# A change to a kernel

A Trainium2 kernel in raw Bass. Each change is traced through the code before it is run; then its result is given, and at the end why.

## The inputs

From the reference program:

~~~python
D_MODEL = 1024
BATCH = 1
SEQ = 1024
DEPTH = 2
DEC_BATCH = 8
DEC_SEQ = 4
PAST_LEN = 1024
PAGE_SIZE = 128
N_MIXERS = 2
EXPAND = 2
BRANCH_W = EXPAND * D_MODEL
CONV_WIDTH = 31
HEAD_DIM = 64
VAL_DIM = 2 * HEAD_DIM
N_HEADS = BRANCH_W // VAL_DIM
N_KV_HEADS = N_HEADS // 4
GROUP = N_HEADS // N_KV_HEADS
Q_W = N_HEADS * 2 * HEAD_DIM
KV_W = N_KV_HEADS * 2 * HEAD_DIM
ROT_DIM = HEAD_DIM // 4
ROPE_THETA = 500000.0
BLOCK_Q = 128
RMS_EPS = 1e-6
LN_EPS = 1e-5
SCALE = HEAD_DIM ** -0.5
N_CONV_LAYERS = (DEPTH + N_MIXERS - 1) // N_MIXERS
N_ATTN_LAYERS = DEPTH // N_MIXERS
kernel_name = 'hybrid_conformer_conv_diff_attn_step'
_drawn_inputs = setup_inputs
def setup_inputs(seed: int = 0) -> dict:
    key = jax.random.key(seed)
    ks = jax.random.split(key, 24)
    f32 = jnp.float32
    nrm = lambda k, shape, s: s * jax.random.normal(k, shape, f32)
    n_pages = PAST_LEN // PAGE_SIZE
    n_phys = (DEC_BATCH * n_pages * 5) // 4
    page_table = jax.random.permutation(ks[5], n_phys)[:DEC_BATCH * n_pages]
    page_table = page_table.reshape(DEC_BATCH, n_pages).astype(jnp.int32)
    return {
        'x_prompt': nrm(ks[0], (BATCH, SEQ, D_MODEL), 1.0),
        'x_sample': nrm(ks[1], (DEC_BATCH, DEC_SEQ, D_MODEL), 1.0),
        'state_conv': nrm(ks[2], (N_CONV_LAYERS, DEC_BATCH, CONV_WIDTH - 1, BRANCH_W), 0.5),
        'cache_k': nrm(ks[3], (N_ATTN_LAYERS, n_phys, PAGE_SIZE, N_KV_HEADS, 2 * HEAD_DIM), 1.0),
        'cache_v': nrm(ks[4], (N_ATTN_LAYERS, n_phys, PAGE_SIZE, N_KV_HEADS, VAL_DIM), 1.0),
        'page_table': page_table,
        'norm_g': 1.0 + nrm(ks[6], (DEPTH, D_MODEL), 0.02),
        'final_norm_g': 1.0 + nrm(ks[7], (D_MODEL,), 0.02),
        'conv_w_in': nrm(ks[8], (N_CONV_LAYERS, D_MODEL, 3 * BRANCH_W), D_MODEL ** -0.5),
        'conv_dw_w': nrm(ks[9], (N_CONV_LAYERS, CONV_WIDTH, BRANCH_W), CONV_WIDTH ** -0.5),
        'conv_dw_b': nrm(ks[10], (N_CONV_LAYERS, BRANCH_W), 0.01),
        'conv_ln_g': 1.0 + nrm(ks[11], (N_CONV_LAYERS, BRANCH_W), 0.02),
        'conv_ln_b': nrm(ks[12], (N_CONV_LAYERS, BRANCH_W), 0.01),
        'conv_w_out': nrm(ks[13], (N_CONV_LAYERS, BRANCH_W, D_MODEL), BRANCH_W ** -0.5),
        'attn_w_in': nrm(ks[14], (N_ATTN_LAYERS, D_MODEL, Q_W + 2 * KV_W + BRANCH_W), D_MODEL ** -0.5),
        'attn_lambda_q1': nrm(ks[15], (N_ATTN_LAYERS, HEAD_DIM), 0.1),
        'attn_lambda_k1': nrm(ks[16], (N_ATTN_LAYERS, HEAD_DIM), 0.1),
        'attn_lambda_q2': nrm(ks[17], (N_ATTN_LAYERS, HEAD_DIM), 0.1),
        'attn_lambda_k2': nrm(ks[18], (N_ATTN_LAYERS, HEAD_DIM), 0.1),
        'attn_subln_g': 1.0 + nrm(ks[19], (N_ATTN_LAYERS, VAL_DIM), 0.02),
        'attn_w_out': nrm(ks[20], (N_ATTN_LAYERS, BRANCH_W, D_MODEL), BRANCH_W ** -0.5),
    }
def setup_inputs(seed=0):
    import zlib
    import numpy as np
    out = dict(_drawn_inputs(seed))
    spreads = {}
    factors = {'final_norm_g': 2.861,
     'conv_dw_b': 6.337,
     'conv_ln_g': 5.872,
     'conv_ln_b': 8.0,
     'attn_lambda_q1': 2.691,
     'attn_lambda_k1': 3.695,
     'attn_lambda_q2': 2.873,
     'attn_lambda_k2': 5.814,
     'attn_subln_g': 8.0}
    for name, (base, spread) in spreads.items():
        noise = np.random.default_rng([zlib.crc32(name.encode()), seed]).standard_normal(out[name].shape)
        drawn = base * np.exp(spread * noise) if base else spread * noise
        out[name] = __import__('jax').numpy.asarray(drawn.astype(out[name].dtype))
    for name, factor in factors.items():
        out[name] = (out[name] * factor).astype(out[name].dtype)
    return out
~~~

## The kernel

This version passes the check below. Parts that the changes do not touch are left out, as marked.

~~~python
from contextlib import ExitStack
import math
import numpy as np
import concourse.bass as bass
from concourse import mybir
F32 = mybir.dt.float32
F32R = mybir.dt.float32r
BF16 = mybir.dt.bfloat16
I32 = mybir.dt.int32
ALU = mybir.AluOpType
ACT = mybir.ActivationFunctionType
AX = mybir.AxisListType
P = 128
D = 1024
KD = D // P
NP_TOK, NB, NT = 1024, 8, 4
NS_TOK = NB * NT
T = NP_TOK + NS_TOK
CH = T // 3
E = 2048
JT = E // P
# ... lines 22 to 24 left out
NG, GH = 4, 4
# ... lines 26 to 30 left out
QT = NP_TOK // P
# ... lines 32 to 56 left out
        self.sem, self.n, self.off = sem, 0, 0
# ... lines 58 to 69 left out
    half = ROT // 2
# ... lines 71 to 89 left out
def build(nc, a, o):
    ctx = ExitStack()
    with ctx:
        def sem(name):
            return ctx.enter_context(nc.semaphore(name))
        base = (nc.sbuf_base + 31) // 32 * 32
        cursor = [base]
        def place(name, shape, dt=F32, at=None):
            size = (int(np.prod(shape[1:])) * 4 + 31) // 32 * 32
            if at is None:
                at = cursor
            t = nc.alloc_sbuf_tensor_at(name, list(shape), dt, offset=at[0])
            at[0] += size
            return t
# ... lines 104 to 114 left out
        eps_rms, eps_ln, neglam, subg, rowcoef = (misc[:, i:i + 1] for i in range(5))
# ... lines 116 to 122 left out
        def slot(n):
            return [slots0 + n * SLOT]
        ps = nc.alloc_psum_tensor("ps", [P, 8, 512], F32)
# ... lines 126 to 141 left out
        gate_d = [scratch("gate0", [JT, P, T]), scratch("gate1", [JT, P, T])]
        q_d = scratch("q_rot", [JT, P, T])
# ... lines 144 to 161 left out
        def make_hi(act, n, s, turn, reused=True, used=None):
# ... lines 163 to 165 left out
            act.activation(whi[s][:, :, :], raw[s][:, :, :], ACT.Copy).then_inc(w_hi, 1)
        def make_lo(pool, n, s):
            pool.wait_ge(w_hi, n + 1)
            pool.tensor_tensor(wlo[s][:, :, :], raw[s][:, :, :], whi[s][:, :, :].bitcast(F32),
                               ALU.subtract).then_inc(w_lo, 1)
        def make_hi_ahead(act, n, d, turn):
            act.wait_ge(raw_in[d], turn * 16)
            act.activation(whi2[d][:, :, :], raw[d][:, :, :], ACT.Copy).then_inc(w_hi, 1)
        def make_lo_ahead(pool, n, d):
            pool.wait_ge(w_hi, n + 1)
            pool.tensor_tensor(wlo2[d][:, :, :], raw[d][:, :, :], whi2[d][:, :, :].bitcast(F32),
                               ALU.subtract).then_inc(w_lo, 1)
# ... lines 178 to 193 left out
        def column_sums(pe, src, bank, start=True, stop=True, col=0):
# ... lines 195 to 200 left out
        def spread(pe, cols9, bank, p0=P - NS_TOK):
# ... lines 202 to 235 left out
        def norm_add(pool, nm, k, first):
            pool.wait_ge(nm.sq_ready, nm.t - KD + k + 1)
            if first:
                pool.tensor_scalar(ssum[:, :], sq[:, :], 1.0, 1.0, ALU.mult, ALU.mult).then_inc(nm.sum_ready, 1)
# ... lines 240 to 258 left out
        def lo_part(engine, nm, k):
            engine.wait_ge(nm.hi_ready, nm.t + k + 1)
            engine.tensor_tensor(Hlo[:, k, :], nm.nh[k % 4][:, :], Hhi[:, k, :].bitcast(F32),
                                 ALU.subtract).then_inc(nm.lo(k)[0], 1)
        def norm_dve(dve, nm, gcol):
            for k in range(KD):
# ... lines 265 to 267 left out
                dve.scalar_tensor_tensor(out=nm.nh[k % 4][:, :], in0=Y[:, k, :], scalar=cols[:, gcol + k:gcol + k + 1],
                                         in1=spread_out(3), op0=ALU.mult, op1=ALU.mult).then_inc(nm.h_ready, 1)
# ... lines 270 to 273 left out
        def norm_act(act, nm):
            for k in range(KD):
                act.wait_ge(nm.h_ready, nm.t + k + 1)
                act.activation(Hhi[:, k, :], nm.nh[k % 4][:, :], ACT.Copy).then_inc(nm.hi_ready, 1)
# ... lines 278 to 293 left out
        at = slot(46)
# ... lines 295 to 300 left out
        at = slot(32)
# ... lines 302 to 373 left out
        def setup_act(act):
# ... lines 375 to 388 left out
            act.activation(cols[:, :], ps[:, 6, 0:N_COLS], ACT.Copy).then_inc(cols_ready, 1)
        def taps_act(act):
            act.wait_ge(dw_turned, 1)
            act.activation(dww[:, :, :], ps[:, 7, 0:JT * TAPS].rearrange("p (j k) -> p j k", j=JT),
                           ACT.Copy).then_inc(dw_ready, 1)
# ... lines 394 to 420 left out
        def lambda_dve(dve):
# ... lines 422 to 443 left out
            dve.scalar_tensor_tensor(out=rowcoef, in0=cc[:, 1:2], scalar=neglam, in1=cc[:, 0:1],
                                     op0=ALU.mult, op1=ALU.add).then_inc(dve_step.sem, dve_step.up())
# ... lines 446 to 461 left out
        at = slot(47)
# ... lines 463 to 468 left out
        at = [slot(32)[0] + 29952]
# ... lines 470 to 558 left out
        def out_proj_sp(sp, op, n0, w, res, nxt, loaded=0):
# ... lines 560 to 592 left out
        with nc.Block() as block:
            @block.sync
            def _(sp):
# ... lines 596 to 598 left out
                def spill(g):
                    sp.wait_ge(sg_done, g + 1)
                    sp.dma_start(gate_d[0][g], sg[:, :]).then_inc(sg_out, 16)
                def load_gate(j):
                    sp.wait_ge(sg_out, 16 * (j + 1))
                    sp.dma_start(sgl[j % 4][:, :], gate_d[0][j]).then_inc(sgl_in[j % 4], 16)
# ... lines 605 to 701 left out
            def _(act):
# ... lines 703 to 715 left out
                n_done = [0]
# ... lines 717 to 730 left out
                def sample_window(j):
# ... lines 732 to 735 left out
                    act.activation(win[:, :, PAD:WIN], U[j % 2][:, PAD + NP_TOK:PAD + T].rearrange(
                        "p (b t) -> p b t", b=NB), ACT.Copy).then_inc(win_ready, 1)
                    act.activation(us[j % 2][:, 526:527], U[j % 2][:, PAD + NP_TOK - 1:PAD + NP_TOK], ACT.Copy)
                    act.activation(tails[:, j, :], U[j % 2][:, NP_TOK:PAD + T], ACT.Copy).then_inc(tails_ready, 1)
# ... lines 740 to 755 left out
                def copy_a(j):
# ... lines 757 to 760 left out
                    act.activation(acc_a[:, :], acc[0], ACT.Copy).then_inc(a_copied, 1)
# ... lines 762 to 776 left out
                act.activation(lsmp[:, :], ps[:, 0, CH:CH + 2 * NS_TOK], ACT.Copy).then_inc(ln_act, 1)
# ... lines 778 to 792 left out
                def gated_hi(j):
                    act.wait_ge(p_ready, j + 1)
                    act.activation(Ghi[:, j, :], tt[j % 5][:, :], ACT.Copy).then_inc(ghi_ready, 1)
# ... lines 796 to 808 left out
            def _(pool):
# ... lines 810 to 812 left out
                n_done = [0]
# ... lines 814 to 847 left out
            def _(dve):
# ... lines 849 to 866 left out
                def gated(j):
# ... lines 868 to 872 left out
                    dve.tensor_tensor(chunks(U[j % 2][:, PAD:PAD + T]), pset(n % 2), chunks(sigb[:, :]),
                                      ALU.mult).then_inc(u_done, 1)
# ... lines 875 to 881 left out
                def tap_a(j, i):
# ... lines 883 to 888 left out
                    else:
                        dve.wait_ge(a_tap, NE * j + i)
                        dve.scalar_tensor_tensor(out=acc[0][:, 0:n], in0=uk, scalar=wk, in1=acc[0][:, 0:n],
                                                 op0=ALU.mult, op1=ALU.add).then_inc(a_tap, 1)
                def tap_b(j, i):
                    uk, wk = U[j % 2][:, 1 + 2 * i:1 + 2 * i + 2 * HALF - 1:2], dww[:, j, 2 * i + 1:2 * i + 2]
                    if i == 0:
                        dve.wait_ge(conv_out, 2 * j)
                        dve.tensor_scalar(acc[1], uk, wk, None, ALU.mult).then_inc(b_tap, 1)
                    else:
                        dve.wait_ge(b_tap, NO * j + i)
                        dve.scalar_tensor_tensor(out=acc[1], in0=uk, scalar=wk, in1=acc[1],
                                                 op0=ALU.mult, op1=ALU.add).then_inc(b_tap, 1)
# ... lines 902 to 913 left out
                def sample_products(j):
# ... lines 915 to 917 left out
                    dve.tensor_tensor(smp[:, :, :, :].rearrange("p b t k -> p (b t) k"), windows,
                                      w_j.to_broadcast([P, NS_TOK, TAPS]), ALU.mult).then_inc(samples, 1)
# ... lines 920 to 964 left out
                dve.tensor_scalar(lmean[:, :], ps[:, 6, 0:NXT], 1.0 / E, None, ALU.mult).then_inc(ln_dve, 1)
                dve.wait_ge(ln_dve, 1)
                dve.tensor_tensor(lroot[:, :], lmean[:, :], lmean[:, :], ALU.mult).then_inc(ln_dve, 1)
                dve.wait_ge(ln_dve, 2)
                dve.scalar_tensor_tensor(out=lroot[:, :], in0=ps[:, 6, 16:16 + NXT], scalar=1.0 / E, in1=lroot[:, :],
                                         op0=ALU.mult, op1=ALU.subtract).then_inc(ln_dve, 1)
# ... lines 971 to 975 left out
                dve.tensor_tensor(lmean[:, :], lmean[:, :], lroot[:, :], ALU.mult).then_inc(ln_dve, 1)
                dve.wait_ge(ln_act, ACT_SAMPLES)
                csmp = C[:, :, NP_TOK:T]
                dve.tensor_tensor(csmp, csmp, lsmp[:, 0:NS_TOK].rearrange("p (o n) -> p o n", o=1).to_broadcast(
                    [P, JT, NS_TOK]), ALU.mult).then_inc(ln_dve, 1)
                dve.wait_ge(ln_dve, DVE_SCALED)
                dve.tensor_tensor(csmp, csmp, lsmp[:, NS_TOK:2 * NS_TOK].rearrange("p (o n) -> p o n", o=1).to_broadcast(
                    [P, JT, NS_TOK]), ALU.subtract).then_inc(ln_dve, 1)
                spread_ps = ps[:, 6:8, :].rearrange("p b n -> p (b n)")
                dve.wait_ge(ln_pe, PE_RSTD)
                for j in range(JT):
                    dve.tensor_tensor(C[:, j, 0:NP_TOK], C[:, j, 0:NP_TOK], spread_ps, ALU.mult).then_inc(c_scaled, 1)
                dve.wait_ge(ln_pe, PE_SHIFT)
                def shifted(j):
                    dve.tensor_tensor(C[:, j, 0:NP_TOK], C[:, j, 0:NP_TOK], spread_ps, ALU.subtract).then_inc(z_ready, 1)
                def gate(j):
                    dve.wait_ge(silu_ready, j + 1)
                    dve.wait_ge(sgl_in[j % 4], 16 * (j // 4 + 1))
                    dve.tensor_tensor(tt[j % 5][:, :], tt[j % 5][:, :], sgl[j % 4][:, :], ALU.mult).then_inc(p_ready, 1)
# ... lines 995 to 1010 left out
        at = slot(26)
# ... lines 1012 to 1029 left out
        def spill_gate(sp, i, s):
            sp.wait_ge(sga_done, 2 * i + s + 1)
            sp.dma_start(gate_d[1][2 * i + s], sga[s][:, :]).then_inc(sga_out[s], 16)
# ... lines 1033 to 1041 left out
        def turn_rows_last(pe, v):
# ... lines 1043 to 1050 left out
            pe.transpose(ps[0:NS_TOK, 6, 0:P], qs[s][:, NP_TOK:T], ident).then_inc(rows_turned, 1)
        def rows_evac(act, v, last=False):
# ... lines 1053 to 1055 left out
            for part in range(3):
                act.wait_ge(rows_turned, 3 * (v - JT) + part + 1)
                if part < 2:
                    act.activation(rows[s][:, 4 * part:4 * part + 4, :],
                                   ps[:, 6 + part, :].rearrange("p (t e) -> p t e", t=4), ACT.Copy
                                   ).then_inc(rows_ready, 1)
                else:
                    b = 6 if last else 3 * (1 - s) + 1
                    act.activation(rows[s][0:NS_TOK, QT, :], ps[0:NS_TOK, b, 0:P], ACT.Copy
                                   ).then_inc(rows_ready, 1)
        OG = place("OG", [P, JT, T], F32, slot(16))
        kraw = place("kraw", [P, NP_TOK], F32, slot(32))
        vraw = place("vraw", [P, QT, P], F32, slot(33))
        khi = place("khi", [P, NP_TOK], F32R, slot(34))
# ... lines 1070 to 1078 stand in the diff
        p1_at, wide_at = [at[0]], slot(44)
        at = slot(0)
        aThi = [place("aThi0", [P, 4, 512], F32R, at), place("aThi1", [P, 8, 512], F32R, at)]
# ... lines 1082 to 1086 left out
        stats = place("stats", [P, GH * QT, 20], F32, at)
        p1 = [place("p1_0", [P, 5 * P], F32, p1_at), place("p1_1", [P, 6 * P], F32, wide_at),
              place("p1_2", [P, NP_TOK], F32, [raw_at[0]]), place("p1_3", [P, NP_TOK], F32, [raw_at[1]])]
        p0_at = [p1_at, wide_at, at, at, at, at, at, slot(46)]
        p0 = [place(f"p0_{i}", [P, (i + 1) * P], F32, p0_at[i]) for i in range(QT)]
# ... lines 1092 to 1116 stand in the diff
                keys = slice(512 * part, 512 * part + 512)
                act.activation(khi[:, keys], kraw[:, keys], ACT.Copy).then_inc(kvhi_ready, 1)
        def k_lo(dve, g, part):
            keys = slice(512 * part, 512 * part + 512)
            dve.wait_ge(kvhi_ready, 3 * g + part + 1)
            dve.tensor_tensor(klo[:, keys], kraw[:, keys], khi[:, keys].bitcast(F32), ALU.subtract).then_inc(k_ready, 1)
# ... lines 1123 to 1129 stand in the diff
            def _(sp):
                sp.dma_start(cos[:, :], a["c_cos"]).then_inc(consts_in, 16)
                sp.dma_start(sin[:, :], a["c_sin"]).then_inc(consts_in, 16)
                def store_q(j, s):
                    sp.wait_ge(qr_ready, j + 1)
                    sp.dma_start(q_d[j], qr[s][:, :]).then_inc(qr_out[s], 16)
# ... lines 1136 to 1145 left out
                with sp.Fori(1, JT // 2) as i:
# ... lines 1147 to 1163 left out
                def gate(i, last):
                    for s in range(2):
                        if not last:
# ... lines 1167 to 1173 left out
                with sp.Fori(1, JT // 2 - 1) as i:
                    gate(i, False)
                for s in range(2):
# ... lines 1177 to 1184 stand in the diff
                    sp.wait_ge(sga_out[s], 16 * JT // 2)
                sp.wait_ge(res_out[1], 16)
            @block.tensor
            def _(pe):
# ... lines 1189 to 1191 left out
                with pe.Fori(1, JT // 2) as i:
# ... lines 1193 to 1196 left out
                def turn_rows(v):
# ... lines 1198 to 1211 left out
                    pe.transpose(ps[0:NS_TOK, b, 0:P], src[:, NP_TOK:T], ident).then_inc(rows_turned, 1)
# ... lines 1213 to 1224 left out
                with pe.Fori(1, JT // 2) as i:
# ... lines 1226 to 1230 left out
            def _(act):
                def copy_out(u, s, turn, first=False, scale=1.0):
# ... lines 1233 to 1236 left out
                    act.activation(chunks(qs[s][:, :]), pset(s), ACT.Copy, scale=scale).then_inc(qs_ready, 1)
# ... lines 1238 to 1244 left out
                for u in range(JT, NQK):
# ... lines 1246 to 1251 left out
                    act.activation(chunks(qs[s][:, :]), pset(s), ACT.Copy).then_inc(qs_ready, 1)
# ... lines 1253 to 1270 left out
            def _(pool):
                norm_pool(pool, norms[1])
                pool.wait_ge(consts_in, 48)
                def rot(u, s, first=False):
# ... lines 1275 to 1278 left out
                    pool.tensor_tensor(qc[s][:, :], qs[s][:, :], cos[:, :], ALU.mult).then_inc(qc_ready, 1)
                rot(0, 0, True)
                rot(1, 1, True)
                with pool.Fori(1, JT // 2) as i:
# ... lines 1283 to 1286 left out
                with pool.Fori(NR // 2, (NQK + JT) // 2) as i:
# ... lines 1288 to 1291 left out
            def _(dve):
# ... lines 1293 to 1296 left out
                def rot(u, s, out_turn):
                    dve.wait_ge(swap_in[s], out_turn * 4 + 64)
                    dve.tensor_tensor(rsn[s][:, :], qw[s][:, :], sin[:, :], ALU.mult).then_inc(rs_ready, 1)
# ... lines 1300 to 1303 left out
                with dve.Fori(0, JT // 2) as i:
# ... lines 1305 to 1315 left out
        def page_number(sp, b, page):
            return sp.value_load(ptab[0:1, bass.ds(b * PAGES + page, 1)], min_val=0, max_val=n_phys - 1)
        def load_keys(sp, b, s, free=None):
            for page in range(PAGES):
# ... lines 1320 to 1322 left out
                sp.dma_start(kpage[s][:, page, :], a["cache_k"][0][bass.ds(n, 1)].rearrange(
                    "o p g e -> (o p) (g e)")).then_inc(keys_in[s], 16)
        NX = GH * QT
        LAG = 6
        UNITS = 12
# ... lines 1328 to 1334 stand in the diff
        N_NM, N_RUN, N_E, N_SA, N_ES, N_SB, N_S, N_LAM, N_T0, N_R1, N_U = 0, 4, 6, 7, 10, 11, 14, 15, 16, 17, 19
        S_STEP = 4
        def due(y, top, steps):
            return [(j, steps[y - UNITS * j]) for j in range(min(y, top - 1) // UNITS + 1) if y - UNITS * j in steps]
# ... lines 1339 to 1363 left out
            return 2 * x + wides(x)
        with nc.Block() as block:
# ... lines 1366 to 1372 stand in the diff
                        if j == 0 and not last:
                            sp.wait_ge(k_ready, 2 * g + 2)
                            load_k(sp, g + 1)
# ... lines 1376 to 1383 stand in the diff
                sp.wait_ge(lam_in, 80)
                load_keys(sp, 0, 0, free=(s_done, 2 * NU * NG))
            @block.tensor
            def _(pe):
                def scores(g, x, n):
# ... lines 1389 to 1392 left out
                    if i == 0:
                        pe.wait_ge(qlo_ready, GH * g + j + 1)
# ... lines 1395 to 1398 left out
                    for m, (ql, kr) in enumerate(((qhi, khi), (qhi, klo), (qlo, khi))):
# ... lines 1400 to 1409 left out
                def turn(g, y):
# ... lines 1411 to 1413 left out
                    if tg >= 2:
                        pe.wait_ge(lo_done, NU * g + tg - 1)
# ... lines 1416 to 1418 left out
                    mm.then_inc(tg_done, 1)
                def values(g, j, half, blocks):
                    nb = 4 + 4 * half
                    if blocks[0] == 0:
                        if half == 0:
                            pe.wait_ge(v_ready, g + j // GH + 1)
                        pe.wait_ge(lo_done, NU * g + UNITS * j + (4 if half == 0 else UNITS - 1))
                        if j >= 1:
                            pe.wait_ge(ssq_done, 2 * (GH * g + j - 1) + half + 1)
                    if half == 1 and blocks[0] == 4:
                        pe.wait_ge(lo_done, NU * g + UNITS * j + UNITS)
# ... lines 1430 to 1433 left out
                                           start=b == 0 and n == 0, stop=b == nb - 1 and n == 2)
                    if blocks[-1] == nb - 1:
# ... lines 1436 to 1441 stand in the diff
                    mm.then_inc(n_done, 1)
                def step(g, y, top):
                    late = y % NU == 0
                    if y < top and not late:
                        scores(g, *tile_of(y))
                    if 0 <= y - LAG < top:
                        turn(g, y - LAG)
                    for h, part in due(y, top, VALUES):
                        values(g, h, *part)
                    if y < top and late:
                        scores(g, *tile_of(y))
                    for h, half in due(y, top, TOTALS):
# ... lines 1454 to 1457 left out
                with pe.Fori(0, NG - 1) as g:
                    for y in range(PRE, NU + PRE):
                        step(g, y, 2 * NU)
                for y in range(PRE, NU + TAIL):
                    step(NG - 1, y, NU)
# ... lines 1463 to 1472 stand in the diff
                    act.wait_ge(s_done, 2 * NU * g - 2 * (1 - part))
                    act.activation(khi[:, keys], kraw[:, keys], ACT.Copy).then_inc(kvhi_ready, 1)
                def v_hi(g):
                    act.wait_ge(vraw_in, 16 * (g + 1))
                    act.wait_ge(pv_done, 2 * GH * g)
                    act.activation(vhi[:, :, :], vraw[:, :, :], ACT.Copy).then_inc(kvhi_ready, 1)
                def exp(g, x, n, c):
                    if n == 0:
                        act.wait_ge(mx_done, 2 * NU * g + 2 * unit_of(x, n) + c + 1)
                    else:
                        act.wait_ge(run_done, 4 * GH * g + wides(x) + 1)
                    if n == 0 and c == 0 and x >= QT:
                        act.wait_ge(tg_done, NU * g + tgroups(x - QT)[-1][0] + 1)
# ... lines 1486 to 1496 left out
                def hi(g, y):
# ... lines 1498 to 1501 left out
                    if j >= 1 and i % 4 == 0 and n == 0:
                        act.wait_ge(pv_done, 2 * (GH * g + j - 1) + half + 1)
                    act.wait_ge(tg_done, NU * g + tg + 1)
                    act.activation(aThi[half][:, b0:b0 + nb, (i % 4) * P:(i % 4 + 1) * P],
                                   ps[:, 4 + tg % 2, 0:nb * P].rearrange("p (b n) -> p b n", b=nb),
                                   ACT.Copy).then_inc(hi_done, 1)
# ... lines 1508 to 1515 stand in the diff
                    act.activation(ssq[:, bass.ds(QT * (GH * g + j) + 4 * half, 4)], ps[:, 6 + half, 0:4], ACT.Copy
                                   ).then_inc(ssq_done, 1)
                def step(g, y, top):
                    j = y // UNITS
                    if y in (NU - 1, NU) and top > NU:
                        k_hi(g + 1, y - NU + 1)
                    if 0 <= y - LAG < top:
                        hi(g, y - LAG)
                    if y < top:
# ... lines 1525 to 1529 left out
                    if y % NU == NEW_VALUES and y < top:
                        v_hi(g + y // NU)
                    if y % UNITS == NEXT_Q and UNITS * (j + 1) < top:
                        q_hi(g, j + 1)
                    for h, half in due(y, top, OUTPUTS):
                        output(g, h, half)
                    for h, half in due(y, top, SUMS):
                        sums(g, h, half)
                act.activation(identb[:, :], ident, ACT.Copy).then_inc(consts_r, 1)
                act.activation(causalb[:, :], causal, ACT.Copy).then_inc(consts_r, 1)
                for y in range(PRE):
                    step(0, y, NU)
                with act.Fori(0, NG - 1) as g:
# ... lines 1543 to 1547 left out
            def _(dve):
# ... lines 1549 to 1563 left out
                def coefficients(g, x):
# ... lines 1565 to 1567 left out
                    if wide:
                        dve.wait_ge(weight_done, 8 * GH * g + 2 * wides(x) + 2)
                        step_up(dve.tensor_reduce(stat(x, N_ES, 2, 2), stat_pairs(x, N_E), AX.X, ALU.mult))
# ... lines 1571 to 1573 left out
                    dve.tensor_reduce(stat(x, N_T0), stat(x, N_S, 2), AX.X, ALU.mult).then_inc(rc_done, 1)
                    dve.reciprocal(stat(x, N_R1), stat(x, N_S + S_STEP)).then_inc(rc_done, 1)
                    if wide:
                        dve.wait_ge(rc_done, 20 * GH * g + coefs(x) + 1)
                        dve.tensor_reduce(stat(x, N_U), stat(x, N_E + 2, 2, N_T0 - N_E - 2), AX.X, ALU.mult
                                          ).then_inc(rc_done, 1)
                    if i == QT - 1:
                        s0 = stats[:, QT * (j % GH):QT * (j % GH) + QT, N_S]
                        dve.tensor_tensor(sumsq[:, bass.ds(QT * (GH * g + j), QT)], s0, s0, ALU.mult)
                def lo(g, y):
# ... lines 1584 to 1587 left out
                    dve.wait_ge(hi_done, NU * g + tg + 1)
                    cs = slice((i % 4) * P, (i % 4 + 1) * P)
                    dve.tensor_tensor(aTlo[half][:, b0:b0 + nb, cs],
# ... lines 1591 to 1596 stand in the diff
                    if y < top:
                        maxes(g, *tile_of(y))
                    if y == NU and top > NU:
                        k_lo(dve, g + 1, 1)
                    if 0 <= y - 1 < top and is_last(y - 1):
# ... lines 1602 to 1607 stand in the diff
                    dve_step.enter(g, 0, 2 * 4 * GH)
                    for y in range(PRE, NU + PRE):
# ... lines 1610 to 1614 left out
            def _(pool):
                def v_lo(g):
                    pool.wait_ge(kvhi_ready, 3 * g + 3)
                    pool.tensor_tensor(vlo[:, :, :], vraw[:, :, :], vhi[:, :, :].bitcast(F32), ALU.subtract
                                       ).then_inc(v_ready, 1)
                def join(g, x):
                    w, last = P * (x % QT + 1), 512 * (parts(x) - 1)
                    a, b = p0[x % QT], p1[x % 4]
                    pool.wait_ge(rc_done, 20 * GH * g + coefs(x + 1))
                    pool.sem_inc(p1_begun, 1)
                    if last:
                        pool.tensor_scalar(b[:, 0:512], b[:, 0:512], stat(x, N_U), stat(x, N_R1),
                                           ALU.mult, ALU.mult).then_inc(pn_done, 1)
                        pool.tensor_scalar(a[:, 0:512], a[:, 0:512], stat(x, N_E), 1.0,
                                           ALU.mult, ALU.mult).then_inc(pn_done, 1)
                    pool.tensor_scalar(b[:, last:w], b[:, last:w], stat(x, N_T0), stat(x, N_R1),
                                       ALU.mult, ALU.mult).then_inc(pn_done, 1)
                    pool.wait_ge(pn_done, 16 * GH * g + x + 1 + 2 * wides(x + 1))
                    pool.tensor_tensor(a[:, 0:w], a[:, 0:w], b[:, 0:w], ALU.add).then_inc(comb_done, 1)
                def step(g, y, top):
                    j = y // UNITS
                    if y < top and is_last(y):
                        join(g, tile_of(y)[0])
                    if y % UNITS == NEXT_Q and UNITS * (j + 1) < top:
                        q_lo(pool, g, j + 1)
                    if y % NU == NEW_VALUES and y < top:
# ... lines 1641 to 1643 left out
                with pool.Fori(0, NG - 1) as g:
# ... lines 1645 to 1648 left out
        at = slot(0)
        kpage.append(place("kpage1", [P, PAGES, NG * VD], F32, at))
        vpage = [place(f"vpage{s}", [P, PAGES, NG * VD], F32, at) for s in range(2)]
        od = place("o_dec", [2 * NG * GH * NT, NG * VD], F32, at)
        sel = place("sel_dec", [P, NG * GH * NT], F32, at)
# ... lines 1654 to 1658 left out
        at = slot(32)
        kT = [place(f"kT{g}", [P, PAST], F32, at if g < 2 else [raw_at[g - 2]]) for g in range(NG)]
        pd = place("p_dec", [P, PAST + NT], F32, at)
        aTd = place("aT_dec", [P, PAGES, NG * GH * NT], F32, at)
        aTn = place("aT_new", [NT, NG * GH * NT], F32, at)
        qsT = place("q_samples", [P, JT, NS_TOK], F32, at)
        knew = place("k_new", [P, NG, NS_TOK], F32, at)
        vnew = [place(f"v_new{s}", [NT, NG * VD], F32, at) for s in range(2)]
        Qz = place("Qz", [P, NG, P], F32, at)
# ... lines 1668 to 1679 stand in the diff
        values_in = [sem("values_in0"), sem("values_in1")]
        qz_zero, qz_ready, kt_turned, kev_act, kev_dve, ds_done = (sem(x) for x in (
# ... lines 1682 to 1687 left out
        with nc.Block() as block:
            @block.sync
            def _(sp):
                def load_values(b, s, free=None):
                    for page in range(PAGES):
                        n = page_number(sp, b, page)
                        if page == 0 and free is not None:
                            sp.wait_ge(*free)
                        sp.dma_start(vpage[s][:, page, :], a["cache_v"][0][bass.ds(n, 1)].rearrange(
# ... lines 1697 to 1709 stand in the diff
                with sp.Fori(0, NB // 2 - 1) as i:
# ... lines 1711 to 1723 stand in the diff
                    for half in range(2):
                        f = 2 * g + half
# ... lines 1726 to 1732 left out
                def score(b):
# ... lines 1734 to 1739 left out
                    for g in range(NG):
                        mm = pe.matmul(ps[:, 2, 0:NT], Qz[:, g, :], knew[:, g, bass.ds(NT * b, NT)],
# ... lines 1742 to 1751 left out
                def scores(b, s, i, before=None, last=None):
                    pe.wait_ge(keys_in[s], 16 * PAGES * (i + 1))
                    for g in range(NG):
# ... lines 1755 to 1757 left out
                        if g == JOIN_AFTER and before is not None:
                            if last is not None:
                                choose(last)
                            pe.wait_ge(og_scaled, 4 * b + 1)
# ... lines 1762 to 1771 left out
                def spread_root(b, part):
                    pe.wait_ge(rcol_ready, b + 1)
                    pe.wait_ge(og_scaled, 4 * b + part)
# ... lines 1775 to 1811 left out
                pe.wait_ge(og_scaled, 4 * NB)
# ... lines 1813 to 1818 left out
            def _(act):
                def keys_out(b, g):
                    act.wait_ge(kt_turned, 2 * NG * b + 2 * g + 1)
                    act.wait_ge(ds_done, b)
                    act.activation(kT[g][:, 0:512], ps[:, 3 + (2 * g) % 3, :], ACT.Copy).then_inc(kev_act, 1)
# ... lines 1824 to 1833 left out
                def values_out(b):
                    act.wait_ge(dpv_done, b + 1)
                    act.activation(od[:, :], ps[:, 7, :], ACT.Copy).then_inc(od_ready, 1)
                def chosen_out(b):
                    act.wait_ge(sel_done, b + 1)
                    act.activation(OG[:, :, bass.ds(NP_TOK + NT * b, NT)],
                                   ps[:, 7, 0:64].rearrange("p (h t) -> p h t", t=NT), ACT.Copy).then_inc(do_ready, 1)
# ... lines 1841 to 1850 left out
                def roots(b):
                    act.wait_ge(spread_ready, 4 * b)
                    act.activation(rcol[:, :], ssq[:, bass.ds(2 * QT * b, 2 * QT)], ACT.Copy).then_inc(rcol_ready, 1)
# ... lines 1854 to 1875 left out
                with act.Fori(1, NB - 1) as b:
                    sequence(b, last=b - 1)
# ... lines 1878 to 1882 left out
                act.activation(dsq[:, :].rearrange("p (h n) -> p h n", h=JT), OG[:, :, NP_TOK:T], ACT.Square
# ... lines 1884 to 1887 left out
            def _(dve):
                dve.memset(Qz[:, :, :], 0.0).then_inc(qz_zero, 1)
                dve.scalar_tensor_tensor(out=ssq[:, :], in0=sumsq[:, :], scalar=RMS_EPS * VD, in1=ssq[:, :],
                                         op0=ALU.mult, op1=ALU.add).then_inc(root_step, 1)
# ... lines 1892 to 1910 left out
                def divide(b):
# ... lines 1912 to 1917 left out
                    dve.tensor_tensor(st6[:, 7:8], st6[:, 6:7], rowcoef, ALU.mult
                                      ).then_inc(dve_step.sem, dve_step.up())
                    dve.wait_ge(dve_step.sem, dve_step.now())
                    dve.tensor_scalar(zc[:, :], rowsel, st6[:, 7:8], None, ALU.mult).then_inc(zc_ready, 1)
# ... lines 1922 to 1924 left out
                    dve.tensor_copy(aTn[:, :], ps[0:NT, 7, 64:128]).then_inc(at_ready, 1)
                def scale(b, part):
# ... lines 1927 to 1934 stand in the diff
                        if g == 0:
                            scale(b, 0)
# ... lines 1937 to 1944 left out
                with dve.Fori(0, NB - 1) as b:
# ... lines 1946 to 1949 left out
                og = OG[:, :, NP_TOK:T]
# ... lines 1951 to 1954 left out
                dve.scalar_tensor_tensor(out=og, in0=og, scalar=subg, in1=d3, op0=ALU.mult, op1=ALU.mult
                                         ).then_inc(smp_step, 1)
                dve.wait_ge(smp_step, 5)
# ... lines 1958 to 1970 stand in the diff
        ohi_ready, y_turned, yo_act, yo_pool, yo_dve, gfin_in, y_out = (sem(x) for x in (
            "ohi_ready", "y_turned", "yo_act", "yo_pool", "yo_dve", "gfin_in", "y_out"))
        def y_banks(t):
            return 2 * ((t + 1) % 4)
        def o_lo(engine, j, done):
            engine.wait_ge(ohi_ready, j + 1)
            og, hi = (x[:, bass.ds(j, 1), :].rearrange("p o n -> p (o n)") for x in (OG, Ghi))
            engine.tensor_tensor(Glo[:, bass.ds(j, 1), :].rearrange("p o n -> p (o n)"), og, hi.bitcast(F32),
                                 ALU.subtract).then_inc(done, 1)
        with nc.Block() as block:
# ... lines 1981 to 2014 left out
            def _(act):
                for half in range(2):
                    with act.Fori(KD * half, KD * half + KD) as j:
                        act.activation(Ghi[:, bass.ds(j, 1), :].rearrange("p o n -> p (o n)"),
                                       OG[:, bass.ds(j, 1), :].rearrange("p o n -> p (o n)"), ACT.Copy
# ... lines 2020 to 2031 left out
            def _(dve):
# ... lines 2033 to 2040 left out
                for t in range(NXT):
                    dve.wait_ge(y_turned, t + 1)
                    dve.scalar_tensor_tensor(out=yo[t][:, 0:512], in0=ps[:, y_banks(t), :], scalar=ncol[:, t:t + 1],
                                             in1=gfin[:, 0:512], op0=ALU.mult, op1=ALU.mult).then_inc(yo_dve, 1)
# ... lines 2045 to 2076 left out
~~~

## The check

Each version is built for the chip and then run in the instruction-level simulator with its race detector on. The run must end, and the outputs must be finite and agree with the reference within bounds. A version can fail by a data race, a semaphore race, a deadlock, NaN or inf, wrong values, a read of memory that it has not written, or a refusal by the build. The simulator fills memory that was never written with NaN and refuses most reads of bytes that still belong to an earlier tile.

## Change 1, to the kernel above

~~~diff
--- before.py
+++ after.py
@@ -1070,9 +1070,10 @@
         klo = place("klo", [P, NP_TOK], F32R, slot(35))
         vhi = place("vhi", [P, QT, P], F32R, slot(36))
         vlo = place("vlo", [P, QT, P], F32R, slot(37))
-        qraw = [place(f"qraw{s}", [P, NP_TOK], F32, slot(38 + s)) for s in range(2)]
+        qraw = place("qraw", [P, NP_TOK], F32, slot(38))
+        gate = place("gate_head", [P, NP_TOK], F32, slot(43))
         qhi = [place(f"qhi{s}", [P, NP_TOK], F32R, slot(40 + s)) for s in range(2)]
-        qlo = [place(f"qlo{s}", [P, NP_TOK], F32R, slot(42 + s)) for s in range(2)]
+        qlo = [place(f"qlo{s}", [P, NP_TOK], F32R, slot(39 + 3 * s)) for s in range(2)]
         at = slot(45)
         ssq = place("ssq", [P, JT * QT], F32, at)
         sumsq = place("exp_sums_sq", [P, JT * QT], F32, at)
@@ -1092,25 +1093,27 @@
         assert at[0] <= slot(16)[0] and slot(46)[0] + 4 * NP_TOK <= 229344
         assert p1_at[0] <= slot(46)[0] and wide_at[0] <= slot(45)[0]
         kraw_in, vraw_in = sem("kraw_in"), sem("vraw_in")
-        qraw_in = [sem("qraw_in0"), sem("qraw_in1")]
+        qraw_in, gate_in = sem("qraw_in"), sem("gate_in")
         consts_r, kvhi_ready, k_ready, v_ready, qhi_ready, qlo_ready = (sem(x) for x in (
             "consts_r", "kvhi_ready", "k_ready", "v_ready", "qhi_ready", "qlo_ready"))
         s_done, mx_done, exp_done, rc_done, pn_done, comb_done = (sem(x) for x in (
             "scores_done", "max_done", "exp_done", "coef_ready", "p1_scaled", "a_ready"))
-        tg_done, hi_done, lo_done, pv_done, oev, n_done, ssq_done, og_done = (sem(x) for x in (
-            "turn_group", "aT_hi", "aT_lo", "pv_done", "o_copied", "osq_total", "ssq_copied", "og_done"))
+        tg_done, hi_done, lo_done, pv_done, oev, n_done, ssq_done, og_gated = (sem(x) for x in (
+            "turn_group", "aT_hi", "aT_lo", "pv_done", "o_copied", "osq_total", "ssq_copied", "og_gated"))
         p1_begun = sem("p1_begun")
         run_done, weight_done = sem("run_max_done"), sem("weight_done")
-        def load_q(sp, h, s):
-            sp.dma_start(qraw[s][:, :], q_d[h][:, 0:NP_TOK]).then_inc(qraw_in[s], 16)
+        def load_q(sp, h):
+            sp.dma_start(qraw[:, :], q_d[h][:, 0:NP_TOK]).then_inc(qraw_in, 16)
+        def load_gate_of(sp, h):
+            sp.dma_start(gate[:, :], gate_d[1][h][:, 0:NP_TOK]).then_inc(gate_in, 16)
         def load_k(sp, g):
             sp.dma_start(kraw[:, :], k_d[g][:, 0:NP_TOK]).then_inc(kraw_in, 16)
         def load_v(sp, g):
             v = o["v_rows_prompt"][0, 0].rearrange("(n p) g e -> p n (g e)", p=P)
             sp.dma_start(vraw[:, :, :], v[:, :, bass.ds(g * VD, VD)]).then_inc(vraw_in, 16)
         def q_hi_first(act):
-            act.wait_ge(qraw_in[0], 16)
-            act.activation(qhi[0][:, :], qraw[0][:, :], ACT.Copy).then_inc(qhi_ready, 1)
+            act.wait_ge(qraw_in, 16)
+            act.activation(qhi[0][:, :], qraw[:, :], ACT.Copy).then_inc(qhi_ready, 1)
         def k_hi_first(act):
             act.wait_ge(kraw_in, 16)
             for part in range(2):
@@ -1123,7 +1126,7 @@
         def q_lo(pool, g, j):
             s = j % 2
             pool.wait_ge(qhi_ready, GH * g + j + 1)
-            pool.tensor_tensor(qlo[s][:, :], qraw[s][:, :], qhi[s][:, :].bitcast(F32), ALU.subtract
+            pool.tensor_tensor(qlo[s][:, :], qraw[:, :], qhi[s][:, :].bitcast(F32), ALU.subtract
                                ).then_inc(qlo_ready, 1)
         with nc.Block() as block:
             @block.sync
@@ -1177,8 +1180,7 @@
                     sp.wait_ge(qr_out[s], 16 * NR // 2)
                     sp.wait_ge(rows_out[s], 32 * NG)
                 load_k(sp, 0)
-                load_q(sp, 0, 0)
-                load_q(sp, 1, 1)
+                load_q(sp, 0)
                 load_v(sp, 0)
                 gate(JT // 2 - 1, True)
                 for s in range(2):
@@ -1328,7 +1330,7 @@
         NU = UNITS * GH
         VALUES = {13: (0, (0,)), 14: (0, (1, 2)), 15: (0, (3,)),
                   18: (1, (0, 1)), 19: (1, (2, 3)), 20: (1, (4, 5)), 21: (1, (6, 7))}
-        OUTPUTS, TOTALS, SUMS = {16: 0, 22: 1}, {19: 0, 25: 1}, {20: 0, 26: 1}
+        OUTPUTS, GATED, TOTALS, SUMS = {16: 0, 22: 1}, {17: 0, 23: 1}, {19: 0, 25: 1}, {20: 0, 26: 1}
         NEW_VALUES, NEXT_Q = 10, 1
         PRE = max(SUMS) - UNITS + 1
         TAIL = PRE
@@ -1366,7 +1368,10 @@
             @block.sync
             def _(sp):
                 sp.wait_ge(qlo_ready, 1)
-                load_q(sp, 2, 0)
+                load_q(sp, 1)
+                load_gate_of(sp, 0)
+                sp.wait_ge(qlo_ready, 2)
+                load_q(sp, 2)
                 def body(g, last=False):
                     for j in range(GH):
                         h = GH * g + j
@@ -1376,8 +1381,11 @@
                             sp.wait_ge(v_ready, g + 1)
                             load_v(sp, g + 1)
                         if j + 3 < GH or not last:
-                            sp.wait_ge(qlo_ready, h + 2)
-                            load_q(sp, h + 3, (j + 3) % 2)
+                            sp.wait_ge(qlo_ready, h + 3)
+                            load_q(sp, h + 3)
+                        if j + 1 < GH or not last:
+                            sp.wait_ge(og_gated, 2 * h + 2)
+                            load_gate_of(sp, h + 1)
                 with sp.Fori(0, NG - 1) as g:
                     body(g)
                 body(NG - 1, last=True)
@@ -1436,6 +1444,7 @@
                         mm.then_inc(pv_done, 1)
                 def total(g, j, half):
                     pe.wait_ge(oev, 2 * (GH * g + j) + half + 1)
+                    pe.wait_ge(og_gated, 2 * (GH * g + j) + half + 1)
                     for q in range(4):
                         mm = pe.matmul(ps[:, 6 + half, q:q + 1], osq[:, q * P:(q + 1) * P], ones[:, 0:1],
                                        start=True, stop=True)
@@ -1463,10 +1472,10 @@
             @block.scalar
             def _(act):
                 def q_hi(g, j):
-                    act.wait_ge(qraw_in[j % 2], 16 * (2 * g + j // 2 + 1))
+                    act.wait_ge(qraw_in, 16 * (GH * g + j + 1))
                     if j >= 2:
                         act.wait_ge(s_done, 2 * NU * g + 2 * UNITS * (j - 1))
-                    act.activation(qhi[j % 2][:, :], qraw[j % 2][:, :], ACT.Copy).then_inc(qhi_ready, 1)
+                    act.activation(qhi[j % 2][:, :], qraw[:, :], ACT.Copy).then_inc(qhi_ready, 1)
                 def k_hi(g, part):
                     keys = slice(512 * part, 512 * part + 512)
                     act.wait_ge(kraw_in, 16 * (g + 1))
@@ -1508,8 +1517,6 @@
                 def output(g, j, half):
                     act.wait_ge(pv_done, 2 * (GH * g + j) + half + 1)
                     act.wait_ge(n_done, 2 * (GH * g + j) + half)
-                    act.activation(OG[:, bass.ds(GH * g + j, 1), 512 * half:512 * half + 512].rearrange(
-                        "p o n -> p (o n)"), ps[:, 6 + half, :], ACT.Copy)
                     act.activation(osq[:, :], ps[:, 6 + half, :], ACT.Square).then_inc(oev, 1)
                 def sums(g, j, half):
                     act.wait_ge(n_done, 2 * (GH * g + j) + half + 1)
@@ -1591,6 +1598,15 @@
                                       ps[:, 4 + tg % 2, 0:nb * P].rearrange("p (b n) -> p b n", b=nb),
                                       aThi[half][:, b0:b0 + nb, cs].bitcast(F32), ALU.subtract
                                       ).then_inc(lo_done, 1)
+                def gated_out(g, j, half):
+                    h = GH * g + j
+                    dve.wait_ge(pv_done, 2 * h + half + 1)
+                    if half == 0:
+                        dve.wait_ge(gate_in, 16 * (h + 1))
+                    dve.scalar_tensor_tensor(
+                        out=OG[:, bass.ds(h, 1), 512 * half:512 * half + 512].rearrange("p o n -> p (o n)"),
+                        in0=gate[:, 512 * half:512 * half + 512], scalar=subg, in1=ps[:, 6 + half, :],
+                        op0=ALU.mult, op1=ALU.mult).then_inc(og_gated, 1)
                 def step(g, y, top):
                     if y == NU - 1 and top > NU:
                         k_lo(dve, g + 1, 0)
@@ -1602,6 +1618,8 @@
                         coefficients(g, tile_of(y - 1)[0])
                     if 0 <= y - LAG < top:
                         lo(g, y - LAG)
+                    for h, half in due(y, top, GATED):
+                        gated_out(g, h, half)
                 for y in range(PRE):
                     step(0, y, NU)
                 with dve.Fori(0, NG - 1) as g:
@@ -1668,12 +1686,10 @@
         zc = place("zc", [P, NG * GH * NT], F32, at)
         assert at[0] <= slot(38)[0]
         at = slot(42)
-        sgh = [place(f"sgh{s}", [P, NP_TOK], F32, at) for s in range(2)]
         sgs = place("sg_samples", [P, JT, NS_TOK], F32, at)
         dsq = place("dsq", [P, JT * NS_TOK], F32, at)
         assert at[0] <= slot(45)[0]
         qk_in, og_scaled = sem("qk_in"), sem("og_scaled")
-        sgh_in = [sem("sgh_in0"), sem("sgh_in1")]
         spread_ready, rcol_ready = sem("spread_ready"), sem("rcol_ready")
         od_ready, sel_done = sem("od_ready"), sem("sel_done")
         root_step = sem("root_step")
@@ -1697,13 +1713,9 @@
                             "o p g e -> (o p) (g e)")).then_inc(values_in[s], 16)
                     sp.dma_start(vnew[s][:, :], o["v_rows_sample"][0][bass.ds(b, 1)].rearrange(
                         "o t g e -> (o t) (g e)")).then_inc(values_in[s], 16)
-                def load_gates(h, s):
-                    sp.dma_start(sgh[s][:, :], gate_d[1][h][:, 0:NP_TOK]).then_inc(sgh_in[s], 16)
                 sp.dma_start(qsT[:, :, :], q_d.rearrange("j p n -> p j n")[:, :, NP_TOK:T]).then_inc(qk_in, 16)
                 sp.dma_start(knew[:, :, :], k_d.rearrange("g p n -> p g n")[:, :, NP_TOK:T]).then_inc(qk_in, 16)
                 sp.dma_start(sgs[:, :, :], gate_d[1].rearrange("j p n -> p j n")[:, :, NP_TOK:T]).then_inc(qk_in, 16)
-                for s in range(2):
-                    load_gates(s, s)
                 load_keys(sp, 1, 1)
                 load_values(0, 0)
                 load_values(1, 1)
@@ -1711,13 +1723,7 @@
                     for s in range(2):
                         b = 2 * i + s
                         load_keys(sp, b + 2, s, free=(kt_turned, 2 * NG * (b + 1)))
-                        for t in range(2):
-                            sp.wait_ge(og_done, 2 * b + t + 1)
-                            load_gates(2 * b + 2 + t, t)
                         load_values(b + 2, s, free=(dpv_done, b + 1))
-                for t in range(2):
-                    sp.wait_ge(og_done, JT - 4 + t + 1)
-                    load_gates(JT - 2 + t, t)
             @block.tensor
             def _(pe):
                 def turn_pages(b, s, g):
@@ -1927,8 +1933,7 @@
                     h, c0 = 2 * b + part // 2, 512 * (part % 2)
                     og = OG[:, bass.ds(h, 1), c0:c0 + 512].rearrange("p o n -> p (o n)")
                     dve.wait_ge(spread_ready, 4 * b + part + 1)
-                    dve.scalar_tensor_tensor(out=og, in0=og, scalar=subg, in1=ps[:, 6, :], op0=ALU.mult,
-                                             op1=ALU.mult).then_inc(og_scaled, 1)
+                    dve.tensor_tensor(og, og, ps[:, 6, :], ALU.mult).then_inc(og_scaled, 1)
                 def sequence(b, before=None):
                     for g in range(NG):
                         keys_out(b, g)
@@ -1958,13 +1963,6 @@
                 dve.tensor_tensor(og, og, sgs[:, :, :], ALU.mult).then_inc(smp_step, 1)
             @block.gpsimd
             def _(pool):
-                with pool.Fori(0, JT // 2) as i:
-                    for s in range(2):
-                        h = 2 * i + s
-                        og = OG[:, bass.ds(h, 1), 0:NP_TOK].rearrange("p o n -> p (o n)")
-                        pool.wait_ge(og_scaled, 2 * h + 2)
-                        pool.wait_ge(sgh_in[s], 16 * (i + 1))
-                        pool.tensor_tensor(og, og, sgh[s][:, :], ALU.mult).then_inc(og_done, 1)
                 pool.wait_ge(smp_step, 6)
         yo = [place(f"yo{t}", [P, D], F32, slot(t)) for t in range(NXT)]
         gfin = place("g_final", [P, D], F32, slot(46))
~~~

### Trace

1. The hunks in order.
   - Placement: `qraw` becomes one buffer at slot 38, new `gate` at slot 43, `qlo[0]` at 39, `qlo[1]` at 42; `qhi` stays at 40 and 41.
   - Semaphores: one `qraw_in`, new `gate_in`, `og_gated` in place of `og_done`; `load_q` loses its slot and `load_gate_of` is added.
   - `q_hi_first`, `q_lo`: read the single `qraw`.
   - Projection block, SP: one q load instead of two.
   - Schedule: `GATED = {17: 0, 23: 1}`.
   - Attention SP: new order of q and gate loads.
   - PE `total`: extra wait on `og_gated`.
   - ACT `q_hi`: new count; `output` loses the copy to OG.
   - DVE: `gated_out` is added, reading banks 6 and 7 and `gate` and writing OG.
   - Decode: `sgh`, its loads, the `og_done` waits and the Pool multiply are removed; `sgs` and `dsq` move to the start of slot 42; `scale` becomes a plain multiply.

2. Does the single `qraw` get overwritten early? Head n is loaded after `qlo_ready` n: head 0 free, head 1 after 1, head 2 after 2, then `sp.wait_ge(qlo_ready, h + 3)` before `load_q(sp, h + 3)`. `q_lo` of head n-1 is the last reader and it waits `qhi_ready`, so ACT's read is also over. Closed.

3. Counts on `qraw_in`: `16 * (GH * g + j + 1)`. Head 1 waits 32, head 5 (g=0, j=5) waits 96, head 15 waits 256. Loads: 3 at first plus h = 0..12, which makes 16, or 256. The Trainium skill's DMA page warns that two DMAs in flight on one semaphore can fill each other's count. Here load n is issued only after load n-1 was consumed, so only one is in flight. The same holds for `gate_in`: load h+1 waits `og_gated` 2h+2, which follows the wait on 16(h+1). Gate loads are head 0 plus h = 0..14, again 16.

4. `qlo[0]` now lies in slot 39. Could Pool write it while the projection block still uses slot 39? The old code had SP load `qraw1` there right after the `qr_out` and `rows_out` waits. Pool's write follows `qhi_ready`, which follows `qraw_in`, whose DMA SP issues after those same waits. The chain orders it. Rewriting a `qlo` buffer for head h+2 follows `q_hi`, which waits `s_done` `2 * NU * g + 2 * UNITS * (j - 1)`, so both reads by PE of head h are over. Closed.

5. The early `load_keys(sp, 0, 0, free=(s_done, 2 * NU * NG))` fills `kpage[0]`, whose placement is left out. Its size is 8*512*4 = 16384 bytes. The decode asserts bound one region at slot 38 and start the other at slot 42, which suggests slots 38 to 41. Those now hold `qraw`, `qlo[0]`, `qhi0`, `qhi1`. PE's last scores follow `qlo_ready` 16, so the full `s_done` count covers all four. `gate`, read by DVE after the scores end, is at 43, outside that range. Slot 44 is `wide_at`, and 4096 bytes fit as the old `qlo[1]` did there.

6. Gate data: who writes `gate_d[1][h]`? `spill_gate`, and SP ends the projection block with `sp.wait_ge(sga_out[s], 16 * JT // 2)`. The first `load_gate_of` is in the next block. Slot 43 was written by attention's `qlo[1]` before. The Python name `gate` is also a local function of the projection SP and of an earlier DVE body; both are local scopes, and `load_gate_of` is defined at build level. No clash in printed lines.

7. Are both `gated_out` calls reached for every head? With PRE = 26-12+1 = 15, the Fori covers y = 15..62: local head 0 at 17 and 23, head 1 at 29 and 35, head 3 at 53 and 59. Head 4 would start at 65, outside. The last group needs y up to 59; PE runs to `NU + TAIL` = 63 exclusive. DVE's tail loop is left out, so its bound is not printed; `TAIL` is the shared constant. This remains a small uncertainty.

8. Deadlock? DVE at y=17 waits `pv_done` 2h+1, set by PE at y=15. PE half 0 needs `lo_done` 12j+4, met by DVE earlier. Half 1 is finished by PE at y=21 and needs `lo_done` 12j+12, whose `lo` runs at y=11+6=17, ahead of `gated_out` in that step. DVE waits for half 1 at y=23. PE's `total` at 19 and 25 needs `og_gated` from 17 and 23. No cycle.

9. SP order for h: `qlo_ready` h+3 comes about y=12h+13, then `og_gated` 2h+2 at 12h+23, then gate h+1, needed at 12h+29. The next q load is h+4 after 12h+25, needed at 12h+37. At h=4g SP arrives about 48g+11; `k_ready` 2g+2 was set at 48g, `v_ready` g+1 near 48g+10, and the next `k_hi` is at 48g+47. No wait faces backwards.

10. PSUM: `output` at 16 reads `ps[:, 6 + half, :]` for Square, and `gated_out` reads the same bank. Both wait only for `pv_done`, so the two reads may overlap. Can this be a bank conflict? The Trainium skill's PSUM page states that ScalarE and VectorE reads of one bank and quadrant at once do collide on silicon, reads against reads included. The check is the simulator's race detector; no printed line shows whether it counts two reads. As memory hazards the pair is harmless: both are reads, and PE overwrites cols 0:4 only after `oev` and `og_gated`. This stays open as the main risk.

11. Operands of `gated_out`: `gate` in SBUF, `subg` a [P,1] column, one tensor from PSUM, fp32 output to SBUF. The PSUM page permits one PSUM tensor input on VectorE. `scale` now has OG and one PSUM input, also legal.

12. `subg` is now read one block earlier. Its producer lines are left out. It shares `misc` with `neglam` and `rowcoef`, and `lambda_dve` is defined in the early part. SP's `lam_in` 80 wait stands before `page_number` reads `ptab`, so it does not by itself show `subg` late. Not decidable from print; modest risk.

13. Values: before, OG = pv * subg * root * gate. Now OG = gate * subg * pv, then times the root spread. The same product; the sum of squares still comes from `ps` through `osq`. Sample columns keep their own `subg` and `sgs` path. Rounding differs only in fp32 order.

14. Decode: the removed Pool loop and `load_gates` take all waits on `og_done` and `sgh_in` along. PE and DVE use `og_scaled`, still incremented once per part. The last block reads OG after the block end. `sgs` and `dsq` are 2048 bytes each in slot 42, under the assert, and `qlo[1]` was last read in the attention block.

15. Weighing: all counts, buffers and schedule positions close. The riskiest new access is DVE's read of banks 6 and 7; its overwrite is closed by `pe.wait_ge(og_gated, 2 * (GH * g + j) + half + 1)`, while its overlap with ACT's read is the one possible fault (B). Next are the unseen `subg` write and DVE tail bound. The forecast is a pass.

Verdict before the run: it passes the check (chance of passing: 77 in 100).

### Result

The version failed with a data race.

~~~text
PsumBankConflict: PSUM bank conflict (core 0): Activation READ(ps) and the earlier DVE READ(ps) both use PSUM bank 7, partitions 0-31, and nothing orders them: the earlier instruction is DVE instruction #1982 and engine Activation is only synchronized with DVE instructions through #1981.
Prior Instruction I-16040 : DVE TensorScalarPtr wait:S[pv_done]>=32 out=[dt.float32@OG_8796_set+16352:[[16896, 128], [1, 512]]] in=[dt.float32@gate_head_8804_set+512:[[1024, 128], [1, 512]], dt.float32@misc_53_set+3:[[24, 128], [1, 1]], dt.float32@ps_set+3584:[[4096, 128], [1, 512]]] op0=AluOpType.mult reverse0=False op1=AluOpType.mult reverse1=False apply_transpose=False is_tensor_scalar_addr=False is_scalar_tensor_tensor=True is_tensor_tensor_scan=False negate_second_output=False  update:S[og_gated]++1
Current Instruction I-14389 : ACT Activation wait:S[osq_total]>=31 out=[dt.float32@osq_8815_set:[[512, 128], [1, 512]]] in=[dt.float32@ps_set+3584:[[4096, 128], [1, 512]], 0, 1, 0] func=ActivationFunctionType.Square  update:S[o_copied]++1
~~~

## Trying a fix

Step 10 found it. ACT's Square, wait `osq_total` 31 = 2*15+1, and DVE's `gated_out`, wait `pv_done` 32 = 2*15+2, both read bank 7 for head 15. DVE's `pv_done` wait is the fault; waiting on `oev` puts its read behind Square.

~~~diff
--- before.py
+++ after.py
@@ -1601,5 +1601,5 @@
                 def gated_out(g, j, half):
                     h = GH * g + j
-                    dve.wait_ge(pv_done, 2 * h + half + 1)
+                    dve.wait_ge(oev, 2 * h + half + 1)
                     if half == 0:
                         dve.wait_ge(gate_in, 16 * (h + 1))
~~~

Square of the same head and half raises `oev` to exactly 2h+half+1 after its own `pv_done` wait, so DVE still reads finished sums. ACT's next read of the bank follows `n_done`, which follows `og_gated`. ACT reaches `output` at 16 and 22, DVE waits at 17 and 23, PE's `total` at 19 and 25, so no cycle shows. Left-out lines of ACT's step, the early use of `subg` and DVE's tail bound remain the risk. Chance of passing: 86 in 100.

The patched version passed the check.

The run confirms that waiting on `oev` removes the bank conflict and that no fault hidden behind it shows in this check; the patched version was not run on a chip. The patch cures the fault: `gated_out` now starts behind the Square of its own head and half. It gives up only the overlap of those two reads in one bank, which is the collision itself, and keeps the whole change. The printed lines show no second place to mend.

## Why change 1 failed

Two engines may not read one PSUM bank and quadrant at once, so a semaphore has to order even two reads. The rule comes from the message and the Trainium skill's PSUM page, where colliding reads mostly returned wrong data, so a chip could meet this fault.

Before the change ACT made both reads, the copy to OG and the Square, in one in-order queue. After it, `lo`, waiting for `hi_done` in the same DVE step, likely ordered the earlier pairs; at y=59 no `lo` is left.

The trace in hindsight. Step 10 found the pair and the rule and left the risk open. Its "As memory hazards the pair is harmless: both are reads" does not answer the bank rule. The skill page it had just cited counts reads against reads, so the remaining question was whether anything orders them. That was never traced. Its "Both wait only for `pv_done`" is also wrong: `output` has `act.wait_ge(n_done, 2 * (GH * g + j) + half)`, which orders only earlier DVE calls.

Step 8 placed `lo` "ahead of `gated_out` in that step" but used this only for deadlock. Comparing `if 0 <= y - LAG < top` at y=53, where 47 < 48 holds, and at y=59, where 53 < 48 does not, would have shown the last half bare. Step 7 listed y=59 without asking what else runs there. Step 15 named the overlap as the one possible fault, yet still forecast a pass. Its "all counts, buffers and schedule positions close" is false, because the schedule positions leave this pair unordered at y=59.

Step 3 wrote head 5 as "g=0, j=5"; with GH=4 it is g=1, j=1, though its 96 is right.

To carry over. When a second engine is given a read or a write of a PSUM bank and quadrant that another engine also accesses, find the semaphore waits that order the two accesses, and check them in the tail steps, where waits of neighbouring work that supplied the order may have ended.
